# A change to a kernel

A Trainium2 kernel in raw Bass. Each change is traced through the code before it is run; then its result is given, and at the end why.

## The inputs

From the reference program:

~~~python
D_MODEL = 1024
BATCH = 1
SEQ = 1024
DEPTH = 1
DEC_BATCH = 1
DEC_SEQ = 2048
PAST_LEN = 128
D_MIX = D_MODEL
SSD_WIDTH = D_MIX // 2
SSD_HEADDIM = 64
SSD_HEADS = SSD_WIDTH // SSD_HEADDIM
SSD_GROUPS = 2
SSD_STATE = 128
SSD_CONV = 5
SSD_CHUNK = 128
SSD_CONV_CH = SSD_WIDTH + 2 * SSD_GROUPS * SSD_STATE
S5_WIDTH = D_MIX - SSD_WIDTH
S5_GROUP_CH = 16
S5_GROUPS = S5_WIDTH // S5_GROUP_CH
S5_STATE = 64
S5_MIN_DECAY = 1e-4
IN_COLS = SSD_WIDTH + SSD_CONV_CH + 2 * SSD_HEADS + S5_WIDTH
N_EXPERTS = 16
N_EXPERT_GROUPS = 4
EXPERTS_PER_GROUP = N_EXPERTS // N_EXPERT_GROUPS
TOP_K = 2
D_EXPERT = D_MODEL // 2
MOE_BLOCK = 128
DEEPNORM_ALPHA = (2 * DEPTH) ** 0.25
DEEPNORM_BETA = (8 * DEPTH) ** -0.25
LN_EPS = 1e-5
RMS_EPS = 1e-5
kernel_name = 'hymba_ssd_s5_deepnorm_moe_encoder'
~~~

The reference program's inputs, by name, type and shape:

~~~text
x_prompt: float32 [1, 1024, 1024]
x_sample: float32 [1, 2048, 1024]
c_prompt: float32 [1, 1024]
c_sample: float32 [1, 1024]
w_ada: float32 [1, 1024, 6144]
b_ada: float32 [1, 6144]
w_in: float32 [1, 1024, 2064]
conv_w: float32 [1, 5, 1024]
conv_b: float32 [1, 1024]
ssd_a_log: float32 [1, 2, 8]
ssd_dt_bias: float32 [1, 2, 8]
ssd_d: float32 [1, 8]
ssd_norm_w: float32 [1, 512]
s5_lam_re: float32 [1, 2, 32, 64]
s5_lam_im: float32 [1, 2, 32, 64]
s5_log_step: float32 [1, 2, 32]
s5_b_re: float32 [1, 32, 64, 16]
s5_b_im: float32 [1, 32, 64, 16]
s5_c_re: float32 [1, 2, 32, 16, 64]
s5_c_im: float32 [1, 2, 32, 16, 64]
s5_d: float32 [1, 512]
s5_w_glu: float32 [1, 512, 512]
s5_b_glu: float32 [1, 512]
w_out: float32 [1, 1024, 1024]
ln1_g: float32 [1, 1024]
ln1_b: float32 [1, 1024]
ln2_g: float32 [1, 1024]
ln2_b: float32 [1, 1024]
w_router: float32 [1024, 16]
b_router: float32 [16]
w_gate: float32 [1, 16, 1024, 512]
w_up: float32 [1, 16, 1024, 512]
w_down: float32 [1, 16, 512, 1024]
~~~

## The kernel

This version passes the check below. Parts that the changes do not touch are left out, as marked.

~~~python
from contextlib import ExitStack
import numpy as np
import concourse.bass as bass
from concourse import mybir
F32 = mybir.dt.float32
I32 = mybir.dt.int32
ALU = mybir.AluOpType
ACT = mybir.ActivationFunctionType
AX = mybir.AxisListType
P = 128
D = 1024
SAMPLE, PROMPT = 2048, 1024
TOK = SAMPLE + PROMPT
KT = D // P
WIDE = 512
NWIDE = TOK // WIDE
WIDE_SAMPLE = SAMPLE // WIDE
TPW = WIDE // P
NT = TOK // P
# ... lines 20 to 22 left out
SSD = 512
HEADS, HD = 8, 64
STATE = 128
# ... lines 26 to 33 left out
C_S, C_P = SAMPLE // T5, PROMPT // T5
C_ALL = C_S + C_P
HALF = T5 * CH5 // P
SPK = T5 // HALF
NE, NG, EPG, DE = 16, 4, 4, 512
STREAMS, BLK = 2, 64
SQ = 32
QUADS = P // SQ
NBLK = -(-(2 * TOK // BLK + NE - 1) // STREAMS)
# ... lines 43 to 64 left out
    def __init__(self, eng, sem, turn=None, per_turn=0, before=0):
        self.eng, self.sem, self.turn, self.per_turn, self.n, self.before = eng, sem, turn, per_turn, 0, before
# ... lines 67 to 69 left out
    def wait(self, back=0):
# ... lines 71 to 91 left out
def adapt(nc, C, S, c_all, w_ada, b_ada, mod, kinds, load_first, on_vector):
    lo, hi = kinds.start * D, kinds.stop * D
    N = hi - lo
# ... lines 95 to 97 left out
    BUFS = 4
    w = w_ada.rearrange("(p k) n -> p k n", p=P)
    with ExitStack() as ctx:
        sb = lambda n, s: ctx.enter_context(nc.sbuf_tensor(f"ada{lo}_{n}", s, F32))
        ct, cs = sb("ct", [P, 2, KT]), sb("cs", [P, KT, 2])
        wt = sb("wt", [P, BUFS, KS, N])
        rows, bias = sb("rows", [2, N]), sb("bias", [2, N])
        c_in, b_in, act_c, mm, kept, added, out = (S(n) for n in ("c_in", "b_in", "act_c", "mm", "kept", "added", "out"))
# ... lines 106 to 149 left out
def project(nc, C, S, A, zs, u, xb, bc, powers_dram):
    CO = CT
    OUTS = CT + 2 * TPW
    RING = 4
    XB = SSD // P + 2
# ... lines 155 to 161 left out
    with ExitStack() as ctx:
        sb = lambda n, s: ctx.enter_context(nc.sbuf_tensor("pro_" + n, s, F32))
        w = C.w_in
        xt = sb("xt", [P, TPW, D])
        ht = sb("ht", [P, 2, KT, WIDE])
# ... lines 167 to 172 left out
        rows = sb("rows", [P, TPW * XB * P])
# ... lines 174 to 203 left out
        with nc.Block() as block:
# ... lines 205 to 332 left out
            def _(pe):
                def modulations():
# ... lines 335 to 348 left out
                    for k in range(4):
                        tr = pe.transpose(mod_bank[:, k * P:(k + 1) * P], ada_rows[:, k::4], C.ident[:])
                    tr.then_inc(mod_turned, 1)
                def turn(m, k):
                    if k == 0:
                        pe.wait_ge(x_here, m * 16 + 16)
                        if m >= 3:
                            pe.wait_ge(unit_kept, (m - 2) * UNITS)
                    pe.wait_ge(h_ready, m * KT + max(k - 1, 0))
                    for a in range(TPW):
                        tr = pe.transpose(turned[k % 2][:, a * P:(a + 1) * P], xt[:, a, k::KT], C.ident[:])
                    tr.then_inc(transposed, 1)
# ... lines 361 to 374 left out
                def unit(m, e):
                    n = m * UNITS + e
                    pe.wait_ge(activated, m * CT + min(XB, 4 + 2 * e))
                    pe.wait_ge(h_ready, min(m + 3, NWIDE) * KT)
                    pe.wait_ge(unit_kept, max(n - 1, 0))
                    for i in range(4):
                        a, c = divmod(e * 4 + i, XB)
                        tr = pe.transpose(turned[e % 2][:, i * P:(i + 1) * P], out[:, m % 2, c, a * P:(a + 1) * P], C.ident[:])
                    tr.then_inc(unit_mm, 1)
# ... lines 384 to 386 left out
                for m in range(NWIDE):
                    j = m % 2
                    pe.wait_ge(h_ready, (m + 1) * KT)
# ... lines 390 to 415 left out
            def _(act):
                def keep_dt(m):
                    act.wait_ge(dt_mm, m + 1)
                    act.wait_ge(dt_back, m)
                    act.activation(part[:], dt_bank[:, :], ACT.Copy).then_inc(dt_part, 1)
                def evict(m, o):
                    bank = ring[o % RING][:, :]
                    act.wait_ge(product, m * OUTS + o + 1)
                    if o < CO:
# ... lines 425 to 428 left out
                        act.activation(raw[:, o, HALO:HALO + WIDE], bank, ACT.Copy).then_inc(evicted, 1)
                    else:
                        q = m * 2 * TPW + o - CO
                        act.wait_ge(stored[q % RING], q // RING * 16)
                        act.activation(stage[:, q % RING, :], bank, ACT.Silu if o < CO + TPW else ACT.Copy).then_inc(evicted, 1)
                def activate(m, c):
# ... lines 435 to 441 left out
                    act.activation(out[:, m % 2, c, :], acc[:, n % 2, :], ACT.Silu, bias=cb[:, c:c + 1]).then_inc(activated, 1)
                def keep_unit(m, e):
                    act.wait_ge(unit_mm, m * UNITS + e + 1)
                    act.wait_ge(rows_stored, m * 16)
                    act.activation(rows[:, e * WIDE:(e + 1) * WIDE], turned[e % 2][:, :], ACT.Copy).then_inc(unit_kept, 1)
                act.dma_start(ada_bias, A["b_ada"][:, 0:2 * D]).then_inc(bias_here, 16)
# ... lines 448 to 451 left out
                act.wait_ge(ada_mm, KT)
                act.activation(ada_rows, ada_bank[:, :], ACT.Copy).then_inc(ada_kept, 1)
                act.wait_ge(mod_turned, 1)
                for j, to in enumerate((shift, shift, scale, scale)):
                    act.activation(to[:, :, j % 2 * 4:j % 2 * 4 + 4],
                                   mod_bank[:, :].rearrange("p (k c) -> p k c", k=4)[:, :, j * DT32:j * DT32 + 2].rearrange("p k s -> p s k"),
                                   ACT.Identity, bias=float(to is scale)).then_inc(mod_ready, 1)
                act.wait_ge(mod_ready, 4)
                for k in range(KT):
                    act.wait_ge(transposed, k + 1)
                    act.activation(ht[:, 0, k, :], turned[k % 2][:, :], ACT.Identity, scale=scale[:, 0, k:k + 1],
                                   bias=shift[:, 0, k:k + 1]).then_inc(h_ready, 1)
# ... lines 464 to 478 left out
def back_and_states(nc, C, S, dt_bias, a_log, xb, u, turned_dram, hb_dram):
    H2 = 2 * HEADS
    BOTH = 2 * T5 * CH5
    QUARTERS, RING = 4, 4
# ... lines 483 to 485 left out
    with ExitStack() as ctx:
        sb = lambda n, s: ctx.enter_context(nc.sbuf_tensor("bas_" + n, s, F32))
        bias, alog, decay = sb("bias", [P, H2]), sb("alog", [P, H2]), sb("decay", [P, H2])
        v, w_dt, to_end = (sb(n, [P, NT, H2]) for n in ("v", "w_dt", "to_end"))
        rows, xw = sb("rows", [P, 2, SSD + 2 * STATE]), sb("xw", [P, 2, SSD])
# ... lines 491 to 499 left out
        here, soft, expd, summed, decayed = (S(n) for n in ("here", "soft", "expd", "summed", "decayed"))
# ... lines 501 to 517 left out
        with nc.Block() as block:
            @block.sync
            def _(sp):
# ... lines 521 to 527 left out
                def load_rows(i):
# ... lines 529 to 531 left out
                    sp.dma_start(rows[:, i % 2, :], xb[c * P:(c + 1) * P, :]).then_inc(rows_here[i % 2], 16)
# ... lines 533 to 542 left out
                sp.dma_start(bias[:], dt_bias.to_broadcast([P, H2])).then_inc(here, 16)
# ... lines 544 to 558 left out
            def _(pool):
# ... lines 560 to 569 left out
                def chunk(i, j):
# ... lines 571 to 576 left out
                    pool.tensor_tensor(by_head(xw[:, j, :]), by_head(rows[:, j, 0:SSD]), wide(C.dt_to_end[:, c, bwd]), ALU.mult).then_inc(weighted, 1)
# ... lines 578 to 634 left out
            def _(act):
# ... lines 636 to 641 left out
                for n, to in enumerate((C.from_start[:, :, fwd], to_end[:, :, fwd], C.whole[:, :, fwd],
                                        C.from_start[:, :, bwd], to_end[:, :, bwd], C.whole[:, :, bwd])):
                    act.wait_ge(summed, n // 2 * 2 + 2)
# ... lines 645 to 654 left out
                def pair(m, j):
# ... lines 656 to 659 left out
                    for s, (at, n) in enumerate(((0, C_S), (C_S, C_P))):
                        act.activation(ut[:, j, :, :, at:at + n].rearrange("p g k c -> p (g k) c"),
                                       ub[s][:, 0:4 * n].rearrange("p (a c) -> p a c", c=n), ACT.Copy).then_inc(ut_ready, 1)
# ... lines 663 to 665 left out
                    for r in range(2):
                        act.activation(w[:, j, r].rearrange("p k d n -> p (k d n)"), wb[r][:, :], ACT.Copy).then_inc(w_ready, 1)
# ... lines 668 to 670 left out
            def _(pe):
                def turn_u(m, j):
# ... lines 673 to 675 left out
                    for g in range(2):
                        for k in range(HALF):
                            n = g * HALF + k
                            pe.transpose(ub[0][:, n * C_S:(n + 1) * C_S], ps[:, j, n * P:(n + 1) * P], C.ident[0:C_S, 0:C_S])
                            tr = pe.transpose(ub[1][:, n * C_P:(n + 1) * C_P], pp[:, j, n * P:(n + 1) * P], C.ident[0:C_P, 0:C_P])
                    tr.then_inc(turned, 1)
                def turn_weights(m, j):
                    pe.wait_ge(dve_made, (m + 1) * PRE)
                    pe.wait_ge(w_ready, m * 2)
                    for r in range(2):
                        for k in range(HALF):
                            for d in range(2):
                                n = k * 2 + d
                                tr = pe.transpose(wb[r][:, n * P:(n + 1) * P], pre[:, j, r, d, k * P:(k + 1) * P], C.ident[:])
                    tr.then_inc(turned_w, 1)
# ... lines 691 to 720 left out
                for n, (mask, heads) in enumerate(((C.le, fwd), (C.gt, fwd), (C.ones, fwd), (C.ge, bwd), (C.lt, bwd), (C.ones, bwd))):
                    pe.matmul(decay_sums[n], mask[:], C.adt[:, :, heads], start=True, stop=True).then_inc(summed, 1)
# ... lines 723 to 725 left out
def scan_forward(nc, C, S, xb, bc, zs, hb_dram, d_skip, y_ssd):
    with ExitStack() as ctx:
        sb = lambda n, s: ctx.enter_context(nc.sbuf_tensor("fwd_" + n, s, F32))
        h_fore, hb = sb("h_fore", [P, 4, SSD]), sb("hb", [P, 2, SSD])
        rows, chan, z = sb("rows", [P, 2, SSD + 2 * STATE]), sb("chan", [P, 2, 4, P]), sb("z", [P, 2, SSD])
# ... lines 731 to 742 left out
        weighted, mixed, off_read, carried, summed, normed = (
# ... lines 744 to 759 left out
        with nc.Block() as block:
            @block.sync
            def _(sp):
                def load(m, j, later=True):
# ... lines 764 to 766 left out
                    sp.dma_start(rows[:, j, :], xb[piece(m), :]).then_inc(rows_here[j], 16)
                    sp.dma_start(chan[:, j], bc[:, :, piece(m)].rearrange("c p n -> p c n")).then_inc(chan_here[j], 16)
                    after = m + 1 + seq_of(m, NT_SAMPLE)
                    sp.dma_start(hb[:, j, :], flat_h(hb_dram[one(after if isinstance(m, int) else sp.snap(after))])).then_inc(hb_here[j], 16)
                    if later:
                        sp.wait_ge(summed, (m - 1) * 2)
# ... lines 773 to 813 left out
            def _(pe):
# ... lines 815 to 848 left out
                def within(m, j, first=False):
                    pe.wait_ge(skipped, m + 1)
                    if not first:
                        pe.wait_ge(summed, m * 2)
# ... lines 853 to 870 left out
            def _(act):
# ... lines 872 to 877 left out
                def squares(m, j):
                    act.wait_ge(summed, (m + 1) * 2)
                    if later(m):
                        act.wait_ge(rooted, m * 2 - 2)
                    act.activation(square[:], y[:, j, :], ACT.Square, accum_out=total[:, j:j + 1]).then_inc(squared, 1)
# ... lines 883 to 891 left out
                def scale(m, j):
                    act.wait_ge(rooted, (m + 1) * 2)
                    act.nop(nofuse=True)
                    act.activation(y[:, j, :], y[:, j, :], ACT.Copy, scale=root[:, j:j + 1]).then_inc(normed, 1)
# ... lines 896 to 928 left out
            def _(dve):
# ... lines 930 to 959 left out
                def add_self(m, j):
# ... lines 961 to 964 left out
                    dve.tensor_tensor(y[:, j, :], off[:, j, :], self_y[:, :], ALU.add).then_inc(summed, 1)
# ... lines 966 to 968 left out
                def gate(m, j):
                    dve.wait_ge(z_here[j], m // 2 * 16 + 16)
                    dve.wait_ge(summed, m * 2 + 1)
                    dve.tensor_tensor(y[:, j, :], y[:, j, :], z[:, j, :], ALU.mult).then_inc(summed, 1)
# ... lines 973 to 990 left out
def s5_tables(C, S, room, lam_re, lam_im, log_step, b_re, b_im, d_skip):
    PD = PAIRS * 2
    taken = 0
# ... lines 994 to 1071 left out
        for of, out, by_k in ((A["x"], A["sin"], 0.0), (A["p"], A["cos"], 1.0)):
# ... lines 1073 to 1094 left out
        C.powers_made = steps.n
# ... lines 1096 to 1188 left out
def s5_outputs(nc, C, S, turned_dram, kernels, c_re, c_im, yg):
    BUFS = 3
# ... lines 1191 to 1193 left out
    LAGS = 2 * T5 - 1
    STORED_AT = (PAIRS // 2, PAIRS * 3 // 4, PAIRS)
    with ExitStack() as ctx:
        sb = lambda n, s: ctx.enter_context(nc.sbuf_tensor("out5_" + n, s, F32))
# ... lines 1198 to 1211 left out
        with nc.Block() as block:
            @block.sync
            def _(sp):
                sp.dma_start(c[0][:], c_re).then_inc(c_here, 16)
                sp.dma_start(c[1][:], c_im).then_inc(c_here, 16)
                for m in range(PAIRS):
                    j, own = m % BUFS, m // BUFS * 16 + 16
# ... lines 1219 to 1223 left out
                    sp.wait_ge(lags_stored[j], own)
                    for g in range(2):
                        for k in range(HALF):
                            rows = bass.AP(tensor=kernels.tensor, offset=((j * 2 + g) * CH5 * LAGS * CH5) + k * SPK * CH5,
                                           ap=[[CH5, SPK], [LAGS * CH5, CH5], [1, TC]])
                            sp.dma_start(toe[:, j, g, k, :], rows).then_inc(toe_here[j], 16)
# ... lines 1230 to 1335 left out
            def _(act):
                def store(first, last):
                    act.wait_ge(gelued, 4 * last)
                    cols = slice(first * 2 * CH5, last * 2 * CH5)
                    act.dma_start(yg[0:SAMPLE, cols].rearrange("(c t) n -> c t n", t=T5), ys[:, :, cols]).then_inc(out, 16)
                    act.dma_start(yg[SAMPLE:TOK, cols].rearrange("(c t) n -> c t n", t=T5), yp[:, :, cols]).then_inc(out, 16)
                for m in range(PAIRS):
# ... lines 1343 to 1345 left out
                    for s, (y, n) in enumerate(((ys, C_S), (yp, C_P))):
                        for g in range(2):
                            cols = slice((m * 2 + g) * CH5, (m * 2 + g + 1) * CH5)
# ... lines 1349 to 1353 left out
    eng.dma_start(to, row.to_broadcast([P, row.shape[-1]])).then_inc(sem, 16)
def mix_out(nc, C, S, y_ssd, yg, x, mod, W, v_dram, h_dram):
    TURNS = NWIDE // 2
    KY = SSD // P
    WR = 32
    YG = WIDE // SQ
    with ExitStack() as ctx:
        sb = lambda n, s: ctx.enter_context(nc.sbuf_tensor("mix_" + n, s, F32))
        wg, wo, wr = sb("wg", [P, KY, SSD]), sb("wo", [P, KT, D]), sb("wr", [P, KT, WR])
        norm_w, b_glu = sb("norm_w", [P, KY]), sb("b_glu", [P, KY])
        g1, scale, shift = sb("g1", [P, 2, D]), sb("scale", [P, 2, D]), sb("shift", [P, 2, D])
# ... lines 1365 to 1378 stand in the diff
        LN = 8
        NORM_LOADS = 16 * 6
        with nc.Block() as block:
            @block.sync
            def _(sp):
                def load_y(m):
                    wide = bass.ds(m * WIDE, WIDE) if not isinstance(m, int) else slice(m * WIDE, (m + 1) * WIDE)
                    for to, of, here in ((yb, yg, yb_here), (ya, y_ssd, ya_here)):
                        for b in range(QUADS):
                            own = slice(b * SSD // QUADS, (b + 1) * SSD // QUADS)
                            sp.dma_start(to[b * SQ:(b + 1) * SQ], of[wide, own].rearrange("(g q) n -> q g n", q=SQ)).then_inc(here, 16)
# ... lines 1390 to 1395 stand in the diff
                for s in range(2):
                    for kind, to, here in ((4, scale, scale_here), (2, g1, norm_here), (3, shift, norm_here)):
                        sp.dma_start(to[:, s, :], mod[s:s + 1, kind * D:(kind + 1) * D].to_broadcast([P, D])).then_inc(here, 16)
# ... lines 1399 to 1408 stand in the diff
                        sp.wait_ge(y_turned, m * 2)
                        sp.nop(nofuse=True)
                        load_y(m)
# ... lines 1412 to 1417 stand in the diff
                pool.tensor_tensor(pick[:], C.ident[:, 0:NE], C.ident[:, WR:WR + NE], ALU.add).then_inc(picked, 1)
                for q in (2, 3):
                    pool.wait_ge(picked, q - 1)
                    pool.tensor_tensor(pick[:], pick[:], C.ident[:, q * WR:q * WR + NE], ALU.add).then_inc(picked, 1)
                pool.wait_ge(scale_here, 32)
                pool.tensor_scalar(scale[:], scale[:], 1.0, None, ALU.add).then_inc(one_added, 1)
                pool.wait_ge(one_added, 1)
                pool.wait_ge(norm_here, NORM_LOADS)
                with pool.Fori(0, TURNS) as t:
                    for j in range(2):
                        s = pool.snap(seq_of(t, WIDE_SAMPLE // 2))
                        for a in range(TPW):
                            r = a % 2
                            n = (t * 2 + j) * TPW + a
                            pool.wait_ge(ln, n * LN + 5)
                            pool.nop(nofuse=True)
# ... lines 1434 to 1441 stand in the diff
                            pool.nop(nofuse=True)
                            pool.tensor_tensor(h[:, r, :], v[:, r, :], flat(scale[:, bass.ds(s, 1), :]), ALU.mult).then_inc(h_made, 1)
                            pool.wait_ge(h_made, n * 2 + 1)
                            pool.nop(nofuse=True)
                            pool.tensor_tensor(h[:, r, :], h[:, r, :], flat(shift[:, bass.ds(s, 1), :]), ALU.add).then_inc(h_made, 1)
            @block.vector
            def _(dve):
                squares = lambda y: y[:].rearrange("p g (k i) -> p g k i", i=SQ)
                turned_to = lambda y: y.rearrange("p k (g q) -> p g k q", q=SQ)
                def turn_y(m, j):
                    dve.wait_ge(yb_here, (m + 1) * 16 * QUADS)
                    dve.transpose(turned_to(gt[:]), squares(yb)).then_inc(y_turned, 1)
# ... lines 1454 to 1459 stand in the diff
                        m = dve.snap(t * 2 + j) if not isinstance(t, int) else t * 2 + j
# ... lines 1461 to 1467 stand in the diff
                        dve.wait_ge(norm_here, NORM_LOADS)
                        dve.wait_ge(x_here[j], t * 16 + 16)
                        for a in range(TPW):
                            r = a % 2
                            dve.wait_ge(mixed, m * TPW + a + 1)
                            dve.wait_ge(v_stored[r], m * 32 + a // 2 * 16)
                            dve.wait_ge(h_made, m * 2 * TPW + (a - r) * 2)
                            dve.nop(nofuse=True)
                            banks = C.bank[2 + 2 * r:4 + 2 * r]
                            steps.done(dve.tensor_tensor(v[:, r, 0:WIDE], banks[0][:, :], flat(g1[:, bass.ds(s, 1), 0:WIDE]), ALU.mult))
                            dve.tensor_tensor(v[:, r, WIDE:D], banks[1][:, :], flat(g1[:, bass.ds(s, 1), WIDE:D]), ALU.mult).then_inc(mix_read, 1)
                            dve.wait_ge(mix_read, m * TPW + a + 1)
                            steps.then(dve.scalar_tensor_tensor(out=v[:, r, :], in0=xt[:, j, a, :], scalar=ALPHA, in1=v[:, r, :],
                                                                op0=ALU.mult, op1=ALU.add))
                            for q in range(2):
                                steps.done(dve.bn_stats(stats[:, q, :], v[:, r, q * WIDE:(q + 1) * WIDE]))
# ... lines 1484 to 1502 stand in the diff
                        products(m, j, a, 1, range(0, KT // 2))
                        if of:
                            summed(*of)
                        products(m, j, a, 1, range(KT // 2, KT))
                        if a:
                            turn_h(m, a - 1)
                        elif not first:
                            turn_h(m - 1, TPW - 1)
                    if more:
                        turn_gate(m + 1, 1 - j)
                return wide
            @block.tensor
            def _(pe):
                def turn_gate(m, j):
                    pe.wait_ge(wg_here, 16)
                    pe.wait_ge(y_turned, m * 2 + 1)
                    for c in range(KY):
                        pe.wait_ge(taken, m * KY + c - 1 if not isinstance(m, int) or m * KY + c >= 1 else 0)
                        for k in range(KY):
                            mul = pe.matmul(C.bank[c % 2][:, :], wg[:, k, c * P:(c + 1) * P], gt[:, k, :], start=k == 0, stop=k == KY - 1)
                        mul.then_inc(glu_mm, 1)
                def products(m, j, a, q, of=range(KT)):
                    if a == 0 and q == 0:
                        pe.wait_ge(gated, (m + 1) * KY)
                    if q == 0:
                        pe.wait_ge(mix_read, m * TPW + max(a - 1, 0))
                    for k in of:
                        mul = pe.matmul(C.bank[2 + 2 * (a % 2) + q][:, :], yt[:, j, k, a * P:(a + 1) * P], wo[:, k, q * WIDE:(q + 1) * WIDE],
                                        start=k == 0, stop=k == KT - 1)
# ... lines 1532 to 1560 stand in the diff
                    for j in range(2):
# ... lines 1562 to 1579 stand in the diff
                    n, r = m * TPW + a, a % 2
                    rows = bass.ds(n * P, P) if not isinstance(n, int) else slice(n * P, (n + 1) * P)
                    act.wait_ge(ln, (n + 1) * LN)
                    act.nop(nofuse=True)
                    act.wait_ge(v_stored[r], m * 32 + a // 2 * 16)
                    act.nop(nofuse=True)
                    act.activation(kept_v[:, r, :], v[:, r, :], ACT.Copy, scale=ALPHA).then_inc(v_scaled, 1)
                    act.wait_ge(v_scaled, n + 1)
                    act.nop(nofuse=True)
                    act.dma_start(v_dram[rows, :], kept_v[:, r, :]).then_inc(v_stored[r], 16)
# ... lines 1590 to 1599 stand in the diff
                def summed(m, a):
                    n = m * TPW + a
                    act.wait_ge(routed, n + 1)
                    act.nop(nofuse=True)
                    where = bass.ds(n, 1) if not isinstance(n, int) else slice(n, n + 1)
                    act.activation(flat(C.logits[:, where, :]), C.bank[6][:, P:P + NE], ACT.Copy).then_inc(kept, 1)
                act.dma_start(norm_w[:], W["ssd_norm_w"]).then_inc(gate_here, 16)
                act.dma_start(b_glu[:], W["s5_b_glu"]).then_inc(gate_here, 16)
                act.dma_start(wg[:].rearrange("p k n -> p (k n)"), W["s5_w_glu"]).then_inc(wg_here, 16)
                act.wait_ge(gate_here, 32)
                wide = in_order(turn_gate, products, turn_h, logits, summed)
                turn_gate(0, 0)
                act.wait_ge(wo_here, 16)
                for k in range(KY):
                    act.activation(wo[:, k, :], wo[:, k, :], ACT.Copy, scale=norm_w[:, k:k + 1]).then_inc(wo_ready, 1)
                wide(0, 0, first=True)
                wide(1, 1)
                with act.Fori(1, TURNS - 1) as t:
                    for j in range(2):
# ... lines 1619 to 1629 stand in the diff
    S.clear()
def route(nc, C, S, b_router, w_gate, w_up, w_down):
    with ExitStack() as ctx:
        sb = lambda n, s, dt=F32: ctx.enter_context(nc.sbuf_tensor("rou_" + n, s, dt))
        b = sb("b", [P, NE])
        prob, masked, tie, both = (sb(n, [P, NT, NE]) for n in ("prob", "masked", "tie", "both"))
        first, second = sb("first", [P, NT, NE]), sb("second", [P, NT, NE])
        top, top2, one = sb("top", [P, NT]), sb("top2", [P, NT]), sb("one", [P, NT])
        group, group_tie = sb("group", [P, NT, NG]), sb("group_tie", [P, NT, NG])
        down_i, down = sb("down_i", [P, NE], I32), sb("down", [P, NE])
        base, base_b = sb("base", [P, NT + 1, NE]), sb("base_b", [P, NT + 1, NE])
        filled, filled_i = sb("filled", [P, NE]), sb("filled_i", [P, NE], I32)
        ends_a, ends_b = sb("ends_a", [P, NE]), sb("ends_b", [P, NE])
# ... lines 1643 to 1645 left out
        behind, owner, other, real_expert = sb("behind", [P, BLOCKS, NE]), sb("owner", [P, BLOCKS]), sb("other", [P, BLOCKS]), sb("real_expert", [P, BLOCKS])
# ... lines 1647 to 1651 left out
        SLOTS = 2 * NT // 4
        LOG_BLK = BLK.bit_length() - 1
        is_row, of_block = sb("is_row", [P, 4, SLOTS, P]), sb("of_block", [P, 4, SLOTS, 2, NBLK])
        quad_i, quad, piece = sb("quad_i", [P, 1], I32), sb("quad", [P, 1]), sb("piece", [P, QUADS, NBLK])
        fan = sb("fan", [P, QUADS, P])
# ... lines 1657 to 1659 left out
        with nc.Block() as block:
            @block.sync
            def _(sp):
                sp.dma_start(b[:], b_router.to_broadcast([P, NE])).then_inc(b_here, 16)
                sp.wait_ge(steps_done, C.route_ranked)
                first = [sp.value_load(C.expert[0:1, s, 0:1], min_val=0, max_val=NE - 1) for s in range(STREAMS)]
                for to, of, here in ((C.wg, w_gate, C.wg_here), (C.wu, w_up, C.wu_here), (C.wd, w_down, C.wd_here)):
# ... lines 1667 to 1670 left out
            def _(pool):
                pool.iota(down_i[:], pattern=[[-1, NE]], base=NE, channel_multiplier=0).then_inc(made, 1)
# ... lines 1673 to 1677 left out
                for a in range(QUADS):
                    pool.tensor_copy(fan[:, a, :].rearrange("p (b q) -> p b q", b=QUADS),
                                     C.ident[:, a * SQ:(a + 1) * SQ].unsqueeze(1).to_broadcast([P, QUADS, SQ])).then_inc(fanned, 1)
            @block.vector
            def _(dve):
# ... lines 1683 to 1772 left out
                for q in range(4):
                    own = slice(q * SLOTS, (q + 1) * SLOTS)
# ... lines 1775 to 1805 left out
            def _(pe):
                pe.wait_ge(steps_done, C.route_chosen)
                for n, mask in enumerate((C.lt, C.ones)):
                    pe.matmul(C.bank[n][:, 0:NT * NE].rearrange("p (t e) -> p t e", e=NE), mask[:], both[:], start=True, stop=True).then_inc(counted, 1)
# ... lines 1810 to 1815 left out
                pe.wait_ge(fanned, QUADS)
# ... lines 1817 to 1821 left out
def last_norm(nc, S, ctx, half, v_dram, v_summed, ln_g_row, ln_b_row, out_sample, out_prompt):
    BUFS = 6
# ... lines 1824 to 1827 left out
    sb = lambda n, s: ctx.enter_context(nc.sbuf_tensor("las_" + n, s, F32))
# ... lines 1829 to 1832 left out
        S(n) for n in ("last_w_here", "totalled", "centre_found", "squared", "rooted", "centred", "shifted"))
    v_here, stored = ([S(f"last_{n}{j}") for j in range(BUFS)] for n in ("v_here", "stored"))
    def weights(sp):
        sp.dma_start(ln_g[:], ln_g_row.to_broadcast([P, D])).then_inc(w_here, 16)
        sp.dma_start(ln_b[:], ln_b_row.to_broadcast([P, D])).then_inc(w_here, 16)
# ... lines 1838 to 1854 left out
    def statistics(act):
        def sum_up(n):
            act.wait_ge(v_here[n % BUFS], n // BUFS * 16 + 16)
            act.activation(v[:, n % BUFS, :], v[:, n % BUFS, :], ACT.Copy, accum_out=total[:, n:n + 1]).then_inc(totalled, 1)
        def find_centre(n):
            act.wait_ge(totalled, n + 1)
            act.activation(minus[:, n:n + 1], total[:, n:n + 1], ACT.Copy, scale=-1.0 / D).then_inc(centre_found, 1)
        def squares(n):
            act.wait_ge(centre_found, n + 1)
            act.wait_ge(squared, n)
            act.activation(junk[:], v[:, n % BUFS, :], ACT.Square, bias=minus[:, n:n + 1], accum_out=square[:, n:n + 1]).then_inc(squared, 1)
# ... lines 1866 to 1873 left out
    def roots(pool):
        for q in range(len(GROUPS)):
            of = slice(first_of[q], first_of[q + 1])
            pool.wait_ge(squared, first_of[q + 1])
            pool.tensor_scalar(root[:, of], square[:, of], 1.0 / D, EPS, ALU.mult, ALU.add).then_inc(rooted, 1)
            pool.wait_ge(rooted, q * 2 + 1)
            pool.tensor_tensor(root[:, of], root[:, of], half[:].to_broadcast([P, GROUPS[q]]), ALU.pow).then_inc(rooted, 1)
# ... lines 1881 to 1900 left out
def experts(nc, C, S, h_dram, mod, w_gate, w_up, w_down, v_dram, ln_g, ln_b, out_sample, out_prompt):
    TURNS = (NBLK - 4) // 2
    assert NBLK == 2 * TURNS + 4
    KD = DE // P
    with ExitStack() as ctx:
        sb = lambda n, s, dt=F32: ctx.enter_context(nc.sbuf_tensor("exp_" + n, s, dt))
# ... lines 1907 to 1909 left out
        h, ht = sb("h", [P, 2, QUADS, D // QUADS]), sb("ht", [P, 2, KT, P])
# ... lines 1911 to 1932 left out
        with nc.Block() as block:
            @block.sync
            def _(sp):
                for s in range(2):
                    sp.dma_start(g2[:, s, :], mod[s:s + 1, 5 * D:6 * D].to_broadcast([P, D])).then_inc(g2_here, 16)
# ... lines 1938 to 1941 left out
                def load(b, to, of, here, read, expert, other):
                    sp.wait_ge(read, b)
                    sp.nop(nofuse=True)
                    for s in range(STREAMS):
                        sp.dma_start(to[:, s, :], flat_w(of[bass.ds(expert[s], 1)]), cond=other[s]).then_inc(here[s], 16)
# ... lines 1947 to 1960 left out
            def _(pool):
                def gather(b, j, wait=True):
# ... lines 1963 to 1969 left out
                    for a in range(QUADS):
                        pool.indirect_dma_start(out=h[:, j, a, :], out_offset=None, in_=h_dram.rearrange("t (b n) -> (t b) n", b=QUADS),
                                                in_offset=bass.IndirectOffsetOnAxis(ap=index[:, j, a:a + 1], axis=0)).then_inc(h_here[j], 16)
                def add_rows(b, j, first=False):
# ... lines 1974 to 1980 left out
                    for s in range(STREAMS):
                        rows = slice(s * BLK, (s + 1) * BLK)
# ... lines 1983 to 1985 left out
                        pool.indirect_dma_start(out=v_dram, out_offset=bass.IndirectOffsetOnAxis(ap=sink[:, j, s:s + 1], axis=0),
                                                in_=out[rows, j, :], in_offset=None, compute_op=ALU.add).then_inc(added, 16)
# ... lines 1988 to 2005 left out
            def _(pe):
                def hidden(b, j, of, bank, here, done, read):
# ... lines 2008 to 2012 left out
                    for k in range(KT):
                        for s in range(STREAMS):
                            rows = slice(s * BLK, (s + 1) * BLK)
                            mul = pe.matmul(bank[rows, :], ht[:, j, k, rows], of[:, s, k * DE:(k + 1) * DE], start=k == 0, stop=k == KT - 1)
                    mul.then_inc(done, 1)
                def down(b, j):
# ... lines 2019 to 2021 left out
                    for bank, read, q in ((out0, out0_read, 0), (out1, out1_read, 1)):
                        pe.wait_ge(read, b)
                        pe.nop(nofuse=True)
                        for k in range(KD):
                            for s in range(STREAMS):
                                rows = slice(s * BLK, (s + 1) * BLK)
# ... lines 2028 to 2030 left out
                def first():
# ... lines 2032 to 2044 left out
            def _(act):
# ... lines 2046 to 2049 left out
                def result(b, j):
                    act.wait_ge(out1_read, b)
                    act.nop(nofuse=True)
                    act.activation(scale[:], g2[:, 0, :], ACT.Copy, scale=C.row_gate[:, 0, one(b)]).then_inc(half_scale, 1)
                def first():
# ... lines 2055 to 2067 left out
            def _(dve):
                def turn(b, j, reused=True):
                    dve.wait_ge(h_here[j], b // 2 * 16 * QUADS + 16 * QUADS)
                    if reused:
                        dve.wait_ge(up_mm, b - 1)
                        dve.nop(nofuse=True)
                    dve.transpose(ht[:, j].rearrange("p k (a q) -> p a k q", a=QUADS),
                                  h[:, j].rearrange("p a (i k) -> p a k i", k=KT)).then_inc(turned, 1)
# ... lines 2076 to 2091 left out
                def result(b, j):
# ... lines 2093 to 2097 left out
                    dve.tensor_tensor(out[:, j, 0:WIDE], out0[:, :], scale[:, 0:WIDE], ALU.mult).then_inc(out0_read, 1)
                    dve.tensor_tensor(out[:, j, WIDE:D], out1[:, :], scale[:, WIDE:D], ALU.mult).then_inc(out1_read, 1)
                def first():
# ... lines 2101 to 2122 left out
def encoder(nc, A, out_sample, out_prompt):
    def scratch(name, shape, dt=F32):
        return nc.dram_tensor(name, shape, dt, kind="Internal").ap()
    with ExitStack() as ctx:
        C = Kept()
        S = Semaphores(nc, ctx)
        kept = lambda name, shape, dt=F32: ctx.enter_context(nc.sbuf_tensor(name, shape, dt))
        C.ident, C.le, C.ge, C.gt, C.lt, C.ones = (kept(n, [P, P]) for n in ("ident", "le", "ge", "gt", "lt", "ones"))
        C.minus_half = kept("minus_half", [P, 1])
        C.bank = [ctx.enter_context(nc.psum_tensor(f"bank{b}", [P, WIDE], F32)) for b in range(8)]
# ... lines 2133 to 2137 left out
        with ExitStack() as front:
            own = lambda n, s: front.enter_context(nc.sbuf_tensor(n, s, F32))
# ... lines 2140 to 2152 left out
            h_back = scratch("h_back", [NT + 2, P, SSD])
            with ExitStack() as of_dt:
                C.dt, C.adt, C.dt_to_end, C.from_start, C.whole = (
                    of_dt.enter_context(nc.sbuf_tensor(n, [P, NT, 2 * HEADS], F32)) for n in ("dt", "adt", "dt_to_end", "from_start", "whole"))
                back_and_states(nc, C, S, A["ssd_dt_bias"], A["ssd_a_log"], xb, u, turned, h_back)
                scan_forward(nc, C, S, xb, bc, zs, h_back, A["ssd_d"], y_ssd)
            with ExitStack() as of_carry:
                load_powers, on_vector = s5_carry(
                    C, S, lambda n, s: of_carry.enter_context(nc.sbuf_tensor("car_" + n, s, F32)), powers)
                adapt(nc, C, S, A["c"], A["w_ada"][0], A["b_ada"], mod, range(2, 6), load_powers, on_vector)
            s5_outputs(nc, C, S, turned, kernels, A["s5_c_re"], A["s5_c_im"], yg)
        C.logits, C.gate = kept("logits", [P, NT, NE]), kept("gate", [P, NT, 2])
        C.expert, C.other = kept("expert", [P, STREAMS, NBLK], I32), kept("other", [P, STREAMS, NBLK], I32)
        C.source, C.sink = kept("source", [P, QUADS, NBLK], I32), kept("sink", [BLK, STREAMS, NBLK], I32)
        C.row_gate = kept("row_gate", [P, 2, NBLK])
        v, h = scratch("v", [TOK + P, D]), scratch("h", [TOK, D])
        mix_out(nc, C, S, y_ssd, yg, A["x"], mod, A, v, h)
        C.route_ranked = 73
        C.wg, C.wu, C.wd = (kept(n, [P, 2, KT * DE]) for n in ("wg", "wu", "wd"))
        C.wg_here, C.wu_here, C.wd_here = ([ctx.enter_context(nc.semaphore(f"{n}_here{j}")) for j in range(2)] for n in ("wg", "wu", "wd"))
        route(nc, C, S, A["b_router"], A["w_gate"][0], A["w_up"][0], A["w_down"][0])
        experts(nc, C, S, h, mod, A["w_gate"][0], A["w_up"][0], A["w_down"][0], v, A["ln2_g"], A["ln2_b"], out_sample, out_prompt)
def layout(a):
    a = dict(a)
    t = np.ascontiguousarray
    for n in ("x", "c"):
        if n not in a:
            a[n] = np.concatenate([a[n + "_sample"].reshape(-1, D), a[n + "_prompt"].reshape(-1, D)])
            del a[n + "_sample"], a[n + "_prompt"]
    a["conv_w"] = t(a["conv_w"][0].T.reshape(CT, P, TAPS).transpose(1, 0, 2))
    a["conv_b"] = t(a["conv_b"][0].reshape(CT, P).T)
    for n in ("ssd_dt_bias", "ssd_a_log"):
        a[n] = a[n].reshape(1, 2 * HEADS)
    def by_quadrant(x):
        b, k, i = QUADS, SSD // P, SQ
        return x.reshape(b, k, i, -1).transpose(0, 2, 1, 3).reshape(P, k, -1)
    for n in ("ssd_norm_w", "s5_b_glu"):
        a[n] = t(by_quadrant(a[n][0]).reshape(P, -1))
    a["w_out"] = t(np.concatenate([by_quadrant(a["w_out"][0][n * SSD:(n + 1) * SSD]) for n in range(2)], 1).reshape(P, -1))
# ... lines 2192 to 2197 stand in the diff
    for n in ("s5_b_re", "s5_b_im"):
        a[n] = t(a[n][0].reshape(PAIRS, 2, N5, CH5).transpose(1, 2, 0, 3).reshape(P, PAIRS, CH5))
    for n in ("s5_c_re", "s5_c_im"):
        a[n] = t(a[n][0].reshape(2, PAIRS, 2, CH5, N5).transpose(2, 4, 1, 0, 3).reshape(P, PAIRS, 2, CH5))
    return a
OUTPUTS = ((1, PROMPT, D), (1, SAMPLE, D))
def kernel(**inputs):
    import concourse.bacc as bacc
    from concourse.bass_utils import run_bass_kernel_spmd
    nc = bacc.Bacc("TRN2", target_bir_lowering=False, num_devices=1)
    arrays, aps = {}, {}
    for name, a in layout({n: np.asarray(v) for n, v in inputs.items()}).items():
# ... lines 2210 to 2215 left out
~~~

## The check

Each version is built for the chip and then run in the instruction-level simulator with its race detector on. The run must end, and the outputs must be finite and agree with the reference within bounds. A version can fail by a data race, a semaphore race, a deadlock, NaN or inf, wrong values, a read of memory that it has not written, or a refusal by the build. The simulator fills memory that was never written with NaN and refuses most reads of bytes that still belong to an earlier tile.

## Change 1, to the kernel above

~~~diff
--- before.py
+++ after.py
@@ -1365,14 +1365,15 @@
         ln_g, ln_b = sb("ln_g", [P, D]), sb("ln_b", [P, D])
         ya, yb = sb("ya", [P, YG, SSD // QUADS]), sb("yb", [P, YG, SSD // QUADS])
         xt = sb("xt", [P, 2, TPW, D])
-        yt, gt, sg = sb("yt", [P, 2, KT, WIDE]), sb("gt", [P, KY, WIDE]), sb("sg", [P, KY, WIDE])
+        yt, gt = sb("yt", [P, 2, KT, WIDE]), sb("gt", [P, KY, WIDE])
         v, h, ht = sb("v", [P, 2, D]), sb("h", [P, 2, D]), sb("ht", [P, KT, P])
+        hq = sb("hq", [P, P // SQ, D // QUADS])
         kept_v = sb("kept_v", [P, 2, D])
         stats, mean = sb("stats", [P, 2, 6]), sb("mean", [P, 2, 2])
         flat = lambda a: a.rearrange("p a n -> p (a n)")
         gate_here, wg_here, wo_here, wr_here, scale_here, norm_here, ya_here, yb_here, one_added, y_turned, wo_ready, glu_mm, taken, gated, mixed, mix_read, ln, rooted, h_made = (
             S(n) for n in ("gate_here", "wg_here", "wo_here", "wr_here", "scale_here", "norm_here", "ya_here", "yb_here", "one_added", "y_turned", "wo_ready", "glu_mm", "taken", "gated", "mixed", "mix_read", "ln", "rooted", "h_made"))
-        h_turned, h_taken, routed, kept, v_scaled = (S(n) for n in ("h_turned", "h_taken", "routed", "kept", "v_scaled"))
+        h_back, h_turned, routed, kept, v_scaled = (S(n) for n in ("h_back", "h_turned", "routed", "kept", "v_scaled"))
         x_here, v_stored, h_stored = ([S(f"{n}{j}") for j in range(2)] for n in ("x_here", "v_stored", "h_stored"))
         pick, part = sb("pick", [P, NE]), sb("part", [P, P])
         wr_cleared, picked, parted, part_kept = (S(n) for n in ("wr_cleared", "picked", "parted", "part_kept"))
@@ -1390,6 +1391,17 @@
                 def load_x(m, j):
                     wide = bass.ds(m * WIDE, WIDE) if not isinstance(m, int) else slice(m * WIDE, (m + 1) * WIDE)
                     sp.dma_start(xt[:, j], x[wide, :].rearrange("(a p) n -> p a n", p=P)).then_inc(x_here[j], 16)
+                def load_h(m, a):
+                    n = m * TPW + a
+                    rows = bass.ds(n * P, P) if not isinstance(n, int) else slice(n * P, (n + 1) * P)
+                    sp.wait_ge(h_stored[a % 2], m * 32 + a // 2 * 16 + 16)
+                    sp.nop(nofuse=True)
+                    if not isinstance(n, int) or n:
+                        sp.wait_ge(h_turned, n)
+                        sp.nop(nofuse=True)
+                    for b in range(QUADS):
+                        own = slice(b * D // QUADS, (b + 1) * D // QUADS)
+                        sp.dma_start(hq[b * SQ:(b + 1) * SQ], h_dram[rows, own].rearrange("(g q) n -> q g n", q=SQ)).then_inc(h_back, 16)
                 load_y(0)
                 sp.dma_start(wo[:].rearrange("p k n -> p (k n)"), W["w_out"]).then_inc(wo_here, 16)
                 load_x(0, 0)
@@ -1399,10 +1411,12 @@
                 sp.dma_start(ln_g[:], W["ln1_g"].to_broadcast([P, D])).then_inc(norm_here, 16)
                 sp.dma_start(ln_b[:], W["ln1_b"].to_broadcast([P, D])).then_inc(norm_here, 16)
                 sp.wait_ge(wr_cleared, 1)
-                sp.dma_start(wr[:, :, 0:NE], W["w_router"].rearrange("(k p) n -> p k n", p=P)).then_inc(wr_here, 16)
+                sp.dma_start(wr[:, :, 0:NE], W["w_router"]).then_inc(wr_here, 16)
                 sp.wait_ge(y_turned, 2)
                 load_y(1)
                 load_x(1, 1)
+                for a in range(TPW - 1):
+                    load_h(0, a)
                 with sp.Fori(1, TURNS) as t:
                     for j in range(2):
                         m = t * 2 + j
@@ -1412,6 +1426,12 @@
                         sp.wait_ge(ln, (m - 1) * TPW * LN)
                         sp.nop(nofuse=True)
                         load_x(m, j)
+                        load_h(m - 2, TPW - 1)
+                        for a in range(TPW - 1):
+                            load_h(m - 1, a)
+                load_h(NWIDE - 2, TPW - 1)
+                for a in range(TPW):
+                    load_h(NWIDE - 1, a)
             @block.gpsimd
             def _(pool):
                 pool.memset(wr[:], 0.0).then_inc(wr_cleared, 1)
@@ -1434,8 +1454,6 @@
                             pool.tensor_scalar(mean[:, r, 1:2], mean[:, r, 1:2], EPS, None, ALU.add).then_inc(rooted, 1)
                             pool.wait_ge(rooted, n * 2 + 1)
                             pool.tensor_tensor(mean[:, r, 1:2], mean[:, r, 1:2], C.minus_half[:], ALU.pow).then_inc(rooted, 1)
-                            pool.wait_ge(h_turned, (n - r) * 2)
-                            pool.nop(nofuse=True)
                             pool.wait_ge(h_stored[r], (t * 2 + j) * 32 + a // 2 * 16)
                             pool.nop(nofuse=True)
                             pool.wait_ge(ln, (n + 1) * LN)
@@ -1454,6 +1472,13 @@
                     dve.wait_ge(ya_here, (m + 1) * 16 * QUADS)
                     dve.wait_ge(mixed, m * TPW - TPW if not isinstance(m, int) or m else 0)
                     dve.transpose(turned_to(yt[:, j, 0:KY, :]), squares(ya)).then_inc(y_turned, 1)
+                def turn_h(n):
+                    dve.wait_ge(h_back, n * 16 * QUADS + 16 * QUADS)
+                    dve.nop(nofuse=True)
+                    if not isinstance(n, int) or n:
+                        dve.wait_ge(parted, n)
+                        dve.nop(nofuse=True)
+                    dve.transpose(turned_to(ht[:]), squares(hq)).then_inc(h_turned, 1)
                 def turn(t, last):
                     steps = Steps(dve, ln, t, 2 * TPW * LN)
                     for j in range(2):
@@ -1461,7 +1486,7 @@
                         s = dve.snap(seq_of(t, WIDE_SAMPLE // 2)) if not isinstance(t, int) else seq_of(t, WIDE_SAMPLE // 2)
                         for k in range(KY):
                             dve.wait_ge(taken, m * KY + k + 1)
-                            dve.tensor_tensor(yt[:, j, KY + k, :], sg[:, k, :], gt[:, k, :], ALU.mult).then_inc(gated, 1)
+                            dve.tensor_tensor(yt[:, j, KY + k, :], yt[:, j, KY + k, :], gt[:, k, :], ALU.mult).then_inc(gated, 1)
                         if not (last and j):
                             dve.wait_ge(gated, (m + 1) * KY)
                             turn_y(m + 1, 1 - j)
@@ -1484,19 +1509,24 @@
                             steps.wait()
                             dve.nop(nofuse=True)
                             steps.done(dve.bn_aggr(mean[:, r, :], flat(stats[:])))
+                            if not isinstance(m, int) or m * TPW + a >= 2:
+                                turn_h(m * TPW + a - 2)
                             dve.wait_ge(rooted, (m * TPW + a + 1) * 2)
                             steps.then(dve.tensor_scalar(v[:, r, :], v[:, r, :], mean[:, r, 0:1], mean[:, r, 1:2], ALU.subtract, ALU.mult))
                             steps.then(dve.tensor_tensor(v[:, r, :], v[:, r, :], ln_g[:], ALU.mult))
                             steps.done(dve.tensor_tensor(v[:, r, :], v[:, r, :], ln_b[:], ALU.add))
                     steps.end_turn()
                 turn_y(0, 0)
-                with dve.Fori(0, TURNS - 1) as t:
+                turn(0, False)
+                with dve.Fori(1, TURNS - 1) as t:
                     turn(t, False)
                 turn(TURNS - 1, True)
+                turn_h(NT - 2)
+                turn_h(NT - 1)
             def in_order(turn_gate, products, turn_h, logits, summed):
                 def wide(m, j, more=True, first=False):
                     for a in range(TPW):
-                        of = (m, a - 2) if a >= 2 else None if first else (m - 1, a + 2)
+                        of = (m, a - 3) if a >= 3 else None if first else (m - 1, a + 1)
                         products(m, j, a, 0)
                         if of:
                             logits(*of)
@@ -1532,29 +1562,25 @@
                     if q == 1 and KT - 1 in of:
                         mul.then_inc(mixed, 1)
                 def turn_h(m, a):
-                    n = m * TPW + a
-                    pe.wait_ge(h_made, n * 2 + 2)
-                    pe.wait_ge(h_taken, n * 2)
-                    pe.wait_ge(kept, n)
-                    for q in range(2):
-                        for k in range(4):
-                            tr = pe.transpose(C.bank[6 + q][:, k * P:(k + 1) * P], h[:, a % 2, (q * 4 + k) * P:(q * 4 + k + 1) * P], C.ident[:])
-                        tr.then_inc(h_turned, 1)
+                    pass
                 def logits(m, a):
                     n = m * TPW + a
-                    pe.wait_ge(h_taken, n * 2 + 2)
+                    if isinstance(n, int) and n == 0:
+                        pe.wait_ge(wr_here, 16)
+                    pe.wait_ge(h_turned, n + 1)
+                    pe.wait_ge(part_kept, n)
                     for r in range(2):
                         for q in range(4):
                             mul = pe.matmul(C.bank[6][q * WR:(q + 1) * WR, 0:P], wr[:, q * 2 + r, :], ht[:, q * 2 + r, :], start=r == 0, stop=r == 1)
                     mul.then_inc(parted, 1)
                 def summed(m, a):
                     pe.wait_ge(part_kept, m * TPW + a + 1)
+                    pe.wait_ge(kept, m * TPW + a)
                     pe.matmul(C.bank[6][:, P:P + NE], part[:], pick[:], start=True, stop=True).then_inc(routed, 1)
                 pe.wait_ge(picked, 3)
                 wide = in_order(turn_gate, products, turn_h, logits, summed)
                 turn_gate(0, 0)
                 pe.wait_ge(wo_ready, KY)
-                pe.wait_ge(wr_here, 16)
                 wide(0, 0, first=True)
                 wide(1, 1)
                 with pe.Fori(1, TURNS - 1) as t:
@@ -1562,18 +1588,16 @@
                         wide(t * 2 + j, j)
                 wide(NWIDE - 2, 0)
                 wide(NWIDE - 1, 1, more=False)
-                logits(NWIDE - 1, TPW - 2)
-                summed(NWIDE - 1, TPW - 2)
-                turn_h(NWIDE - 1, TPW - 1)
-                logits(NWIDE - 1, TPW - 1)
-                summed(NWIDE - 1, TPW - 1)
+                for a in range(1, TPW):
+                    logits(NWIDE - 1, a)
+                    summed(NWIDE - 1, a)
             @block.scalar
             def _(act):
                 def turn_gate(m, j):
                     act.wait_ge(gated, m * KY)
                     for c in range(KY):
                         act.wait_ge(glu_mm, m * KY + c + 1)
-                        act.activation(sg[:, c, :], C.bank[c % 2][:, :], ACT.Sigmoid, bias=b_glu[:, c:c + 1]).then_inc(taken, 1)
+                        act.activation(yt[:, j, KY + c, :], C.bank[c % 2][:, :], ACT.Sigmoid, bias=b_glu[:, c:c + 1]).then_inc(taken, 1)
                 def products(m, j, a, q, of=None):
                     pass
                 def turn_h(m, a):
@@ -1590,10 +1614,6 @@
                     act.wait_ge(h_made, n * 2 + 2)
                     act.nop(nofuse=True)
                     act.dma_start(h_dram[rows, :], h[:, r, :]).then_inc(h_stored[r], 16)
-                    act.wait_ge(parted, n)
-                    for q in range(2):
-                        act.wait_ge(h_turned, n * 2 + q + 1)
-                        act.activation(ht[:, q * 4:q * 4 + 4, :].rearrange("p k n -> p (k n)"), C.bank[6 + q][:, :], ACT.Copy).then_inc(h_taken, 1)
                 def logits(m, a):
                     act.wait_ge(parted, m * TPW + a + 1)
                     act.activation(part[:], C.bank[6][:, 0:P], ACT.Copy).then_inc(part_kept, 1)
@@ -1619,11 +1639,12 @@
                         wide(t * 2 + j, j)
                 wide(NWIDE - 2, 0)
                 wide(NWIDE - 1, 1, more=False)
-                logits(NWIDE - 1, TPW - 2)
-                summed(NWIDE - 1, TPW - 2)
+                logits(NWIDE - 1, TPW - 3)
+                summed(NWIDE - 1, TPW - 3)
                 turn_h(NWIDE - 1, TPW - 1)
-                logits(NWIDE - 1, TPW - 1)
-                summed(NWIDE - 1, TPW - 1)
+                for a in range(TPW - 2, TPW):
+                    logits(NWIDE - 1, a)
+                    summed(NWIDE - 1, a)
                 for r in range(2):
                     act.wait_ge(v_stored[r], NT // 2 * 16)
                     act.wait_ge(h_stored[r], NT // 2 * 16)
@@ -2192,6 +2213,7 @@
     by_column = a["s5_w_glu"][0].reshape(SSD, QUADS, SSD // P, SQ).transpose(0, 2, 1, 3).reshape(SSD, SSD)
     a["s5_w_glu"] = t(by_quadrant(by_column).reshape(P, -1))
     a["b_router"] = a["b_router"].reshape(1, NE)
+    a["w_router"] = t(a["w_router"].reshape(QUADS, KT, SQ, NE).transpose(0, 2, 1, 3).reshape(P, KT, NE))
     by_state = lambda x: t(x.reshape(2, PAIRS, 2, N5).transpose(2, 3, 1, 0).reshape(P, 2 * PAIRS))
     a["s5_lam_re"], a["s5_lam_im"] = by_state(a["s5_lam_re"][0]), by_state(a["s5_lam_im"][0])
     a["s5_log_step"] = t(a["s5_log_step"][0].reshape(2, PAIRS, 2).transpose(2, 1, 0).reshape(2, 2 * PAIRS))
~~~

### Trace

1. The diff, in its order.
- Buffers: `sg` (8 KiB per partition) goes and `hq` [P,4,256] (4 KiB) comes. Semaphore `h_back` replaces `h_taken`.
- SP: `load_h(m, a)` reads `h_dram` back into `hq` through four DMAs. `wr` is loaded from a new layout. Calls stand before, inside and after the loop.
- Pool: the wait on `h_turned` before writing `h` goes.
- DVE: `turn_h(n)` transposes `hq` to `ht`. The gate multiplies in place in `yt`. Turn 0 is peeled, and two `turn_h` calls come at the end.
- `in_order`: logits and sum lag by 3 tiles, formerly 2.
- PE: `turn_h` is empty. `logits` waits on `wr_here`, `h_turned`, `part_kept`; `summed` also waits on `kept`. The tail has three tiles.
- ACT: the sigmoid writes `yt[:, j, KY+c]`. The copies to `ht` go, and the tail is reordered.
- Host: `w_router` is permuted.

2. Do the values match? `hq[b*32+q, g, n]` holds row g*32+q, feature b*256+n. `squares(hq)` splits n into k (8) and i (32). The block transpose into `turned_to(ht[:])` gives `ht[b*32+i, k, g*32+q]`, feature b*256+k*32+i. The host's `reshape(QUADS, KT, SQ, NE).transpose(0, 2, 1, 3)` puts feature b*256+k*32+i at partition b*32+i, slot k. The matmuls cover slots q*2+r, all eight, and `pick` sums the four quadrants. `wr[:, :, 0:NE]` and the source are both [128,8,16]. The values agree.

3. Can the DRAM read precede the store? Tile 0 waits `h_stored[0]` for 16, tile 1 `h_stored[1]` for 16, tile 2 `h_stored[0]` for 32, tile 23 `h_stored[1]` for 5*32+16+16=192. Store n+2 on one semaphore is issued only after pool's `h_stored[r]` wait for tile n's store, so one store per semaphore is in flight. The Trainium skill's DMA page says only the full increment means landed, and these waits ask for it.

4. Can `h_back` be met by mixed increments? Tile n asks for n*64+64. Tile n+1's four DMAs wait `h_turned` >= n+1, and that transpose had itself waited for 64(n+1). Only one tile's loads are in flight, and the same wait protects `hq` from overwriting. The maximum is 1536. It closes.

5. `ht`: `turn_h(n)` waits `parted` >= n, posted by the last matmul of `logits(n-1)`. PE reads after `h_turned` >= n+1. Matmuls complete in order. Outside Pool, `h` is now read only by the store DMA, and pool still waits `h_stored[r]`; the removed wait protected the removed PE reads.

6. In-place gate. ACT writes `yt[:, j, KY+c]` for m after `glu_mm` >= m*4+c+1. PE's `turn_gate(m)` follows all products of m-1 and m-2 in its stream, so the older readers of slot j are finished. ACT also waits `gated` >= m*4. DVE reads after `taken`, and products wait `gated` >= (m+1)*4. `turn_y` writes only slots 0 to 3. Every former `sg` use is replaced.

7. Is there a deadlock at the start? Let p = 4m+a. PE and ACT handle logits p-3 at p; ACT stores p-1 at p; DVE turns p-2 at p. DVE at p=2 needs load 0, which needs ACT's store at p=1 and DVE tile 0. SP reached it after `y_turned` 2. DVE gives `h_turned` 1; PE at p=3 passes `mix_read` 2 and does logits 0. ACT follows with `parted` 1. DVE at p=3 turns tile 1; `parted` 1 is posted because `mixed` 4 came after logits 0.

8. The middle trip, SP m=3. `load_y(3)` follows load of tile 6, which needs `h_turned` 6 (tile 5, DVE p=7) and the store of tile 6 (ACT p=7). DVE wants y3 at the start of m=2, before p=8, so it is obtainable. `load_x(3)` waits `ln` 64, all tiles of m=0 and 1. Then tile 7 needs `h_turned` 7, DVE p=8, whose x2 was loaded earlier. Tile 10 needs DVE p=11, and x3 is needed only at p=12. No cycle.

9. The last trip. Inside the loop m=5 loads tiles 15 to 18; the tail loads 19 to 23. The order is contiguous. PE's tail does tiles 21, 22, 23. ACT does 21, stores 23, then 22 and 23. DVE's `turn_h(22)` and `turn_h(23)` follow its last turn; the latter waits `parted` 23, which PE posts with `h_turned` 23. The logits tail drains.

10. Peeled turn. `turn(0, False)` takes integers; `m * TPW + a >= 2` skips tiles below 0, and `Fori(1, 2)` starts at tile 8. Integer t already works at `TURNS - 1`. The body of `Steps` is left out, so its treatment of 0 cannot be quoted. `wr_here` is awaited in the integer call for n=0, the first reader of `wr`.

11. Bank 6. `logits(n)` writes columns 0:128 after `part_kept` >= n, so ACT's read of those columns is done. `summed(n)` writes columns 128:144 after `kept` >= n. But does anything order `logits(n)` after ACT's read of columns 128:144 for n-1? That read posts `kept` n, and `logits(n)` does not await it. The chain through `h_turned` n+1 leads to ACT's store of tile n, which precedes `summed(n-1)` on ACT. Only at p=n+3 with a=0 do `gated` and `taken` supply the order.

12. How serious is that? The bytes are disjoint. The Trainium skill's PSUM page says different addresses in one bank and quadrant still collide if simultaneous. After `routed` n, PE has four 512-column products, then eight more, before `logits(n)`, and also needs the transpose. ACT's next instruction after `routed` is the 16-column copy. Overlap in time is therefore remote, though not excluded by a semaphore.

13. Legality: the new transpose has the form of `turn_y`, SBUF to SBUF in whole 32 blocks. The DMAs take partitions from dim 0. Space shrinks by 4 KiB.

14. Values, read-back order, buffer reuse and progress all close. The riskiest new access is SP's read of `h_dram`, closed by `sp.wait_ge(h_stored[a % 2], m * 32 + a // 2 * 16 + 16)`. What remains is the bank 6 neighbour access of step 11, disjoint in bytes and far apart in time; it would matter only to a detector that orders whole banks. The forecast is a pass, with a data race as the main alternative.

Verdict before the run: it passes the check (chance of passing: 72 in 100).

### Result

The version failed with a data race.

~~~text
PsumBankConflict: PSUM bank conflict (core 0): PE WRITE(bank6) and the earlier Activation READ(bank6) both use PSUM bank 6, partitions 0-31, and nothing orders them: the earlier instruction is Activation instruction #1148 and engine PE is only synchronized with Activation instructions through #1147.
Prior Instruction I-10636 : ACT Activation out=[dt.float32@logits_set+16:[[384, 128], [1, 16]]] in=[dt.float32@bank6_set+128:[[512, 128], [1, 16]], 0, 1, 0] func=ActivationFunctionType.Copy  update:S[count22_w_in_here1]++1
Current Instruction I-9868 :  PE Matmult wait:S[count33_picked]>=2 out=[dt.float32@bank6_set:[[512, 32], [1, 128]]] in=[dt.float32@mix_ht_set:[[1024, 128], [1, 128]], dt.float32@mix_wr_set:[[256, 128], [1, 32]]] start_tensor_calc=True stop_tensor_calc=False tile_size=(128, 32) tile_position=(0, 0) 
~~~

## Trying a fix

Step 11 found it. ACT #1148 reads `bank6_set+128` into `logits_set+16`, so it is `summed` of tile 1 and posts `kept` 2. PE's write at column 0 waits for 2, matching `part_kept` in `logits` of tile 2, which covers ACT only through #1147. `logits` must await `kept`.

~~~diff
--- before.py
+++ after.py
@@ -1570,4 +1570,5 @@
                     pe.wait_ge(h_turned, n + 1)
                     pe.wait_ge(part_kept, n)
+                    pe.wait_ge(kept, n)
                     for r in range(2):
                         for q in range(4):
~~~

`kept` n is posted by the copy of tile n-1 out of bank 6, so the first matmul of tile n now follows it. ACT needs only `routed` n for that copy, which PE posts before `logits(n)`, also in the tail, so no cycle arises. The wait in `summed` becomes redundant but harmless. Bytes do not change. The residual risk is a fault of the read-back or peeled turn that the first message hid. Chance of passing: 86 in 100.

The patched version passed the check.

The pass confirms that `kept` n supplies the missing order; the rest of the change passed with it, though the patched version was not run on a chip. This cures the fault. It gives up the overlap of ACT's copy of tile n-1 with PE's `logits(n)`. "ACT needs only `routed` n" leaves out ACT's earlier instructions, such as the store of tile n, but none of them awaits `logits(n)`.

## Why change 1 failed

The rule goes by bank and partitions, not by bytes: accesses of two engines to the same bank and quadrant must be ordered, so here PE's write must come after ACT's last read there. It comes from the checker's message, and the Trainium skill's PSUM page agrees.

Before the change, PE's `turn_h` held `pe.wait_ge(kept, n)` ahead of `logits(n)`; the change emptied it. On a chip twelve matmuls stand between `summed` of tile 1 and `logits` of tile 2 on PE, so an overlap is unlikely, but nothing excludes it (not run).

The trace in hindsight. Step 11 found the pair and the missing wait, and showed correctly that `gated` and `taken` order the pair only at a=0. Tile 2, at p=5 with a=1, is the first tile without that help.

Step 12 went wrong. It replaced an ordering with elapsed time: "Overlap in time is therefore remote, though not excluded by a semaphore." Its count of four products and then eight more also fails at the end: only four stand between `summed` of tile 20 and `logits` of tile 21, and none stands before `logits` of tiles 22 and 23, where only the waits, such as the one for the transpose, can hold PE back. Step 14 then kept a data race only as the main alternative, as a matter for "a detector that orders whole banks". That gave too little weight to the race detector that the check runs and to the PSUM page cited in step 12, which asks for guarding by bank and quadrant, not by address.

Step 1 noted that PE's `turn_h` is empty but did not list its removed `pe.wait_ge(kept, n)`. Set beside the new `pe.wait_ge(part_kept, n)`, that deleted line shows which protection was lost. The patched version puts it back in `logits`. The counts 1536 for `h_back` and 192 for the last `h_stored` hold.

To carry over. When a change removes or moves a PE wait on a PSUM reader, as by emptying the block that held it, check that the next PE write to the same bank and quadrant still waits for that reader's last access, even in other columns. Intervening matmuls are not an order.
